# A change to a kernel

A Trainium2 kernel in raw Bass. Each change is traced through the code before it is run; then its result is given, and at the end why.

## The inputs

From the reference program:

~~~python
D_MODEL = 1024
BATCH = 1
SEQ = 512
DEPTH = 1
DEC_BATCH = 8
DEC_SEQ = 4
PAST_LEN = 4096
PAGE_SIZE = 128
RET_HEADS = 4
RET_DK = 128
RET_DV = 128
GLA_HEADS = 4
GLA_DK = 64
GLA_DV = 128
GLA_GATE_RANK = 16
GLA_GATE_TAU = 16.0
D_FF = 2816
CONV_WIDTH = 3
CHUNK = 64
ROPE_BASE = 10000.0
EPS = 1e-6
SPLIT_SIZES = (RET_HEADS * RET_DK, RET_HEADS * RET_DK, RET_HEADS * RET_DV, RET_HEADS * RET_DV,
               GLA_HEADS * GLA_DK, GLA_HEADS * GLA_DK, GLA_HEADS * GLA_DV, GLA_HEADS * GLA_DV,
               GLA_GATE_RANK, D_MODEL, D_MODEL)
D_IN = (2 * RET_HEADS * RET_DK + 2 * RET_HEADS * RET_DV + 2 * GLA_HEADS * GLA_DK
        + 2 * GLA_HEADS * GLA_DV + GLA_GATE_RANK + 2 * D_MODEL)
kernel_name = 'hybrid_retention_gla_convffn_step'
_drawn_inputs = setup_inputs
def setup_inputs(seed: int = 0) -> dict:
    key = jax.random.key(seed)
    ks = jax.random.split(key, 24)
    f32 = jnp.float32
    def nrm(k, shape, scale):
        return jax.random.normal(k, shape, f32) * scale
    def gain(k, shape):
        return 1.0 + 0.02 * jax.random.normal(k, shape, f32)
    return {
        'x_prompt': nrm(ks[0], (BATCH, SEQ, D_MODEL), 1.0),
        'x_sample': nrm(ks[1], (DEC_BATCH, DEC_SEQ, D_MODEL), 1.0),
        'state_ret': nrm(ks[2], (DEPTH, DEC_BATCH, RET_HEADS, RET_DK, RET_DV), 0.3),
        'state_gla': nrm(ks[3], (DEPTH, DEC_BATCH, GLA_HEADS, GLA_DK, GLA_DV), 0.3),
        'cache_conv': nrm(ks[4], (DEPTH, DEC_BATCH, CONV_WIDTH - 1, D_FF), 1.0),
        'ln1': gain(ks[5], (DEPTH, D_MODEL)),
        'w_in': nrm(ks[6], (DEPTH, D_MODEL, D_IN), D_MODEL ** -0.5),
        'w_gate_up': nrm(ks[7], (DEPTH, GLA_GATE_RANK, GLA_HEADS * GLA_DK), GLA_GATE_RANK ** -0.5),
        'b_gate_up': nrm(ks[8], (DEPTH, GLA_HEADS * GLA_DK), 0.1),
        'g_ret': gain(ks[9], (DEPTH, RET_HEADS * RET_DV)),
        'g_gla': gain(ks[10], (DEPTH, GLA_HEADS * GLA_DV)),
        'w_ret_out': nrm(ks[11], (DEPTH, RET_HEADS * RET_DV, D_MODEL), (RET_HEADS * RET_DV) ** -0.5),
        'w_gla_out': nrm(ks[12], (DEPTH, GLA_HEADS * GLA_DV, D_MODEL), (GLA_HEADS * GLA_DV) ** -0.5),
        'w_o': nrm(ks[13], (DEPTH, D_MODEL, D_MODEL), D_MODEL ** -0.5),
        'ln2': gain(ks[14], (DEPTH, D_MODEL)),
        'w_up': nrm(ks[15], (DEPTH, D_MODEL, 2 * D_FF), D_MODEL ** -0.5),
        'conv_w': nrm(ks[16], (DEPTH, CONV_WIDTH, D_FF), CONV_WIDTH ** -0.5),
        'conv_b': nrm(ks[17], (DEPTH, D_FF), 0.02),
        'w_down': nrm(ks[18], (DEPTH, D_FF, D_MODEL), D_FF ** -0.5),
        'ln_f': gain(ks[19], (D_MODEL,)),
    }
def setup_inputs(seed=0):
    import zlib
    import numpy as np
    out = dict(_drawn_inputs(seed))
    spreads = {}
    factors = {'g_ret': 8.0, 'g_gla': 8.0, 'ln2': 2.74, 'conv_b': 5.473, 'ln_f': 2.84}
    for name, (base, spread) in spreads.items():
        noise = np.random.default_rng([zlib.crc32(name.encode()), seed]).standard_normal(out[name].shape)
        drawn = base * np.exp(spread * noise) if base else spread * noise
        out[name] = __import__('jax').numpy.asarray(drawn.astype(out[name].dtype))
    for name, factor in factors.items():
        out[name] = (out[name] * factor).astype(out[name].dtype)
    return out
~~~

## The kernel

This version passes the check below. Parts that the changes do not touch are left out, as marked.

~~~python
from contextlib import ExitStack
import numpy as np
import concourse.bass as bass
from concourse import mybir
F32 = mybir.dt.float32
F32R = mybir.dt.float32r
U32 = mybir.dt.uint32
ALU = mybir.AluOpType
ACT = mybir.ActivationFunctionType
P = 128
D_MODEL, SEQ, DEC_BATCH, DEC_SEQ, PAST_LEN = 1024, 512, 8, 4, 4096
HEADS, RET_DK, DV, GLA_DK, RANK = 4, 128, 128, 64, 16
D_FF, CONV_WIDTH, CHUNK, EPS = 2816, 3, 64, 1e-6
NS = DEC_BATCH * DEC_SEQ
NT = SEQ + NS
HALF = NT // 2
NJ = SEQ // P
NC = SEQ // CHUNK
KD = D_MODEL // P
KF = D_FF // P
UC = 256
# ... lines 22 to 25 left out
HEAD_UNITS = [("gq", GQ), ("gk", GK), ("ga", GA), ("gv", GV), ("gv", GV + UC), ("rq", RQ), ("rq", RQ + UC),
              ("rk", RK), ("rk", RK + UC), ("rv", RV), ("rv", RV + UC), ("gg", GG), ("gg", GG + UC),
              ("rg", RG), ("rg", RG + UC)]
U_GATE = len(HEAD_UNITS)
# ... lines 30 to 36 stand in the diff
C2_DS, C2_QD, C2_TL, C2_TLS, C2_BM, C2_U, C2_U4, C2_N = 0, 128, 256, 272, 276, 284, 412, 444
def constants():
# ... lines 39 to 45 left out
    scale = RET_DK ** -0.5
# ... lines 47 to 70 left out
class Steps:
    def __init__(self, eng, sem):
        self.eng, self.sem, self.n, self.off = eng, sem, 0, 0
    def did(self, ins):
        ins.then_inc(self.sem, 1)
        self.n += 1
    def wait(self):
        self.eng.wait_ge(self.sem, self.off + self.n)
# ... lines 79 to 85 stand in the diff
    after = {
        (1, 0): [("vec",)], (1, 1): [("cache",)], (2, 1): [("sc",)], (3, 0): [("z",), ("zs",), ("la",)], (3, 1): [("v", 0)],
# ... lines 88 to 122 left out
def build(nc, A, O):
    USE = aux_uses()
# ... lines 125 to 127 left out
    T = NT * 4
    def at(name, shape, off, dt=F32):
        return nc.alloc_sbuf_tensor_at(name, shape, dt, offset=base + off)
    UB = KD * UC * 4
    raw = [at(f"raw{s}", [P, KD, UC], UB * s) for s in range(2)]
    whi = [at(f"whi{s}", [P, KD, UC], UB * (2 + s), F32R) for s in range(2)]
    wlo = [at(f"wlo{s}", [P, KD, UC], UB * (4 + s), F32R) for s in range(2)]
    o = 6 * UB
    resid = at("resid", [P, KD, NT], o)
# ... lines 137 to 145 stand in the diff
    o += (C1_N + NV) * 4
    rstd = at("rstd", [P, NT], o)
    rstd_col = at("rstd_col", [P, 8], o)
    R = o + T
# ... lines 150 to 204 left out
    pt = at("pt", [P, KF, 18], o)
# ... lines 206 to 217 left out
    rst = at("rst", [P, DV], vg_o + 6912)
    mhi = at("mhi", [P, KD, NT], R, F32R)
# ... lines 220 to 227 stand in the diff
    seqs = ext[:, 2 + SEQ:EXT].rearrange("p (b t) -> p b t", t=DEC_SEQ + 2)
    conv_seqs = cb[:, 2 + SEQ:EXT].rearrange("p (b t) -> p b t", t=DEC_SEQ + 2)[:, :, 0:DEC_SEQ]
# ... lines 230 to 236 stand in the diff
    ident = c1[:, C1_ID:C1_ID + P]
    ones = c1[:, C1_ONE:C1_ONE + P]
    eps = c1[:, C1_EPS:C1_EPS + 1]
    def vec(i):
        return vecs[:, i:i + 1]
    mm = ctx.enter_context(nc.psum_tensor("mm", [P, 4, 512], F32))
    ax = ctx.enter_context(nc.psum_tensor("ax", [P, 4, 512], F32))
    def slot(j):
        return mm[:, 2 * j:2 * j + 2, 0:HALF]
    def halves(t):
        return t.rearrange("p (a b) -> p a b", a=2)
    def bank(name, b):
        return ax[:, 2 * (USE[name] % 2) + b, :]
# ... lines 250 to 252 left out
    def sem(name):
        return ctx.enter_context(nc.semaphore(name))
    ln1_in = sem("ln1_in")
    c1_in, c2_in, vec_in, cache_in, rope_in, wg_in = map(sem, ("c1_in", "c2_in", "vec_in", "cache_in", "rope_in", "wg_in"))
    x_in = [sem(f"x_in{j}") for j in range(NJ + 1)]
    w0_in = [sem(f"w0_in{c}") for c in range(NJ)]
    landed = [sem(f"landed{s}") for s in range(2)]
    hi_ready, lo_ready = sem("hi_ready"), sem("lo_ready")
    hi0_part, lo0_part = sem("hi0_part"), sem("lo0_part")
    filled = [sem(f"filled{j}") for j in range(2)]
# ... lines 263 to 277 stand in the diff
    s0g_in, s0g_out, gst_out = map(sem, ("s0g_in", "s0g_out", "gst_out"))
# ... lines 279 to 286 left out
    rst_out = sem("rst_out")
# ... lines 288 to 301 stand in the diff
    FW = [n + 16 for n in F0]
    FU = [n + 4 for n in FW]
    FD = [n + KF for n in FU]
    def aux_wait_filled(eng, name):
        k = USE[name]
        eng.wait_ge(aux_filled[k % 2], k // 2 + 1)
    def aux_wait_drained(eng, name):
        k = USE[name]
        eng.wait_ge(aux_drained[k % 2], k // 2 + 1)
    def aux_take(eng, name):
        k = USE[name]
        if k >= 2:
            eng.wait_ge(aux_drained[k % 2], k // 2)
    def filled_sem(name):
        return aux_filled[USE[name] % 2]
    def drained_sem(name):
        return aux_drained[USE[name] % 2]
# ... lines 319 to 328 left out
        big, small = (vg, vgs) if h < HEADS else (vr, vrs)
# ... lines 330 to 332 left out
    def _(sp):
# ... lines 334 to 344 left out
        w_down = A["w_down"][0].rearrange("(k p) n -> p k n", p=P)
        w_ret = A["w_ret_out"][0].rearrange("(k p) n -> p k n", p=P)
        w_gla = A["w_gla_out"][0].rearrange("(k p) n -> p k n", p=P)
        def load(s, free, first, second, n1=4, n2=4):
            if free is not None:
                if not isinstance(free, int):
                    free = sp.snap(free)
                sp.wait_ge(lo_ready, free)
            sp.dma_start(raw[s][:, 0:n1, :], first).then_inc(landed[s], 16)
            sp.dma_start(raw[s][:, n1:n1 + n2, :], second).then_inc(landed[s], 16)
        def cols(w, c):
            return w[:, 0:4, bass.ds(c, UC)], w[:, 4:8, bass.ds(c, UC)]
        for u, (_, c) in enumerate(HEAD_UNITS[1:], 1):
# ... lines 358 to 369 left out
        with sp.Fori(1, 3) as it:
            for n in range(2):
                u = U_WO + n
                load(u % 2, it * 2 + (u - 3), *cols(w_o, it * 512 + (UC * n - 512)))
# ... lines 374 to 395 stand in the diff
        st = Steps(pool, pool_step)
        def spread(out, v3, v, h, ready, last_ready):
# ... lines 398 to 496 left out
        with pool.Fori(0, KF // 2) as i:
            for j in range(2):
# ... lines 499 to 502 left out
                pool.wait_ge(drained[j], i * 2 + FU[j] + 1)
                pool.wait_ge(ext_prev, t + 1)
                pool.tensor_copy(pt[:, bass.ds(t, 1), 0:2], ext[:, SEQ:SEQ + 2].unsqueeze(1)).then_inc(pool_step, 1)
                pool.tensor_copy(pt[:, bass.ds(t, 1), 2:18].rearrange("p o (b t) -> p o b t", t=2),
                                 seqs[:, :, DEC_SEQ:DEC_SEQ + 2].unsqueeze(1)).then_inc(ext_saved, 1)
# ... lines 508 to 513 stand in the diff
        pool.wait_ge(s0r_out[1], 32)
        pool.wait_ge(rst_out, 64)
    @block.scalar
    def _(act):
        st = Steps(act, act_step)
        def run(out, in_, func, done, **kw):
            return act.activation(out, in_, func, **kw).then_inc(done, 1)
        def hi(u, s, landed_count, slot_free=None):
            act.wait_ge(landed[s], landed_count - (32 if s == 0 else 0))
            if slot_free is not None:
                act.wait_ge(*slot_free)
            run(whi[s][:, :, :], raw[s][:, :, :], ACT.Copy, hi_ready)
# ... lines 526 to 528 left out
        def square(f, places):
            n = squares[0]
            if n > 1:
                act.wait_ge(acc_done, n - 1)
            run(places[n % 2][:, :], resid[:, f, :], ACT.Square, sq_done)
            squares[0] += 1
        squares = [0]
# ... lines 536 to 559 left out
                run(vecs[:, :], bank("vec", 0)[:, 0:NV], ACT.Copy, drained_sem("vec"))
# ... lines 561 to 691 left out
        with act.Fori(0, KF // 2) as i:
            for j in range(2):
# ... lines 694 to 696 left out
                if j == 1:
                    act.wait_ge(gelu_done, t)
                run(cb[:, 0:CONV], ext[:, 0:CONV], ACT.Identity, cb_first, scale=vecs[:, bass.ds(t + V_CW, 1)],
                    bias=vecs[:, bass.ds(t + V_CB, 1)])
                if j == 1:
# ... lines 702 to 781 stand in the diff
        act.dma_start(O[0][0].rearrange("(j p) d -> p j d", p=P)[:, j, :], y_nat[:, j, :]).then_inc(y_out_a, 16)
        act.wait_ge(y_out_a, 16)
    @block.vector
    def _(dve):
        st = Steps(dve, dve_step)
        def lo(u, s, count):
            dve.wait_ge(hi_ready, count)
            dve.tensor_tensor(wlo[s][:, :, :], raw[s][:, :, :], whi[s][:, :, :].bitcast(F32), ALU.subtract
                              ).then_inc(lo_ready, 1)
# ... lines 791 to 796 left out
        adds = [0]
        def add_square(out, places, first):
            n = adds[0]
            dve.wait_ge(sq_done, n + 1)
            if first:
                dve.tensor_copy(out[:, :], places[n % 2][:, :]).then_inc(acc_done, 1)
            else:
                dve.wait_ge(acc_done, n)
                dve.tensor_tensor(out[:, :], out[:, :], places[n % 2][:, :], ALU.add).then_inc(acc_done, 1)
            adds[0] += 1
# ... lines 807 to 1058 left out
        with dve.Fori(0, KF // 2) as i:
            st.off = i * 6
            for j in range(2):
# ... lines 1062 to 1077 left out
                dve.scalar_tensor_tensor(cb[:, 0:CONV], ext[:, 2:2 + CONV], vecs[:, bass.ds(t + (V_CW + 2 * KF), 1)],
                                         cb[:, 0:CONV], op0=ALU.mult, op1=ALU.add).then_inc(conv_done, 1)
            u = U_UP
            lo(u + 2, u % 2, i * 2 + (u + 3))
            for j in range(2):
# ... lines 1083 to 1119 stand in the diff
            if e == 0:
                ins.then_inc(last_rstd, 1)
            else:
# ... lines 1123 to 1141 stand in the diff
    def _(pe):
        def product(j, s, jj, ks, xh, xl, first=True, last=True, ready=None, banks=(0, 1)):
            for n, (kw, kx) in enumerate(ks):
# ... lines 1145 to 1147 left out
                wh, wl = whi[s][:, kw, c], wlo[s][:, kw, c]
                for m, (w, x) in enumerate(((wh, xh), (wh, xl), (wl, xh))):
                    for a in banks:
                        ins = pe.matmul(mm[:, 2 * j + a, 0:HALF], w, x[:, kx, HALF * a:HALF * (a + 1)],
# ... lines 1152 to 1154 left out
        def small(out, w, x, start=True, stop=True, done=None):
            ins = pe.matmul(out, w, x, start=start, stop=stop, skip_group_check=True)
            if done is not None:
                ins.then_inc(done, 1)
        def turn(out, in_, done=None):
            ins = pe.transpose(out, in_, ident[0:in_.shape[0], 0:in_.shape[0]])
            if done is not None:
                ins.then_inc(done, 1)
        def turn_tokens(name, src):
            aux_take(pe, name)
            for j in range(NJ):
                turn(bank(name, 0)[:, P * j:P * (j + 1)], src[:, P * j:P * (j + 1)])
            turn(bank(name, 1)[0:NS, 0:P], src[:, SEQ:NT], filled_sem(name))
# ... lines 1168 to 1220 left out
                turn(bank("vec", 0)[:, 0:NV], vrow[:, :], filled_sem("vec"))
# ... lines 1222 to 1391 left out
        def up(i, first=False):
# ... lines 1393 to 1397 left out
            for n in range(2):
                u = U_UP + n
                pe.wait_ge(lo_ready, i * 2 + (u + 1))
                for j in range(2):
                    pe.wait_ge(drained[j], i * 2 + (FU[j] + n))
                    product(j, u % 2, j, every, nhi, nlo, ready=ready if first and n == 0 and j == 0 else None
                            ).then_inc(filled[j], 1)
# ... lines 1405 to 1476 stand in the diff
OUTPUTS = [(1, SEQ, D_MODEL), (DEC_BATCH, DEC_SEQ, D_MODEL), (1, 1, HEADS, RET_DK, DV), (1, DEC_BATCH, HEADS, RET_DK, DV),
           (1, 1, HEADS, GLA_DK, DV), (1, DEC_BATCH, HEADS, GLA_DK, DV), (1, 1, CONV_WIDTH - 1, D_FF),
           (1, DEC_BATCH, CONV_WIDTH - 1, D_FF)]
# ... lines 1480 to 1492 left out
~~~

## The check

Each version is built for the chip and then run in the instruction-level simulator with its race detector on. The run must end, and the outputs must be finite and agree with the reference within bounds. A version can fail by a data race, a semaphore race, a deadlock, NaN or inf, wrong values, a read of memory that it has not written, or a refusal by the build. The simulator fills memory that was never written with NaN and refuses most reads of bytes that still belong to an earlier tile.

## Change 1, to the kernel above

~~~diff
--- before.py
+++ after.py
@@ -30,7 +30,9 @@
 U_WO = U_GATE + 12
 U_UP = U_WO + 4
 U_DOWN = U_UP + KF
-U_END = U_DOWN + 12
+KH = KF // 2
+MD = 4
+PARTS = 7 * MD
 V_LN1, V_LN2, V_LNF, V_GRET, V_GGLA, V_CW, V_CB = 0, 8, 16, 24, 28, 32, 32 + 3 * KF
 NV = V_CB + KF
 C1_ID, C1_ONE, C1_EPS, C1_N = 0, 128, 256, 264
@@ -79,7 +81,8 @@
 def aux_uses():
     names = ["ln1", ("x", NJ)] + [("x", j) for j in range(NJ)]
     names += [s[0] if len(s) == 1 and s[0] in ("rstd1", "vec", "cache") else s for s in middle_order() if s[0] in PSUM_STEPS]
-    names += ["rstd2"] + [("tail", i) for i in range(3)] + [("y", m) for m in range(KD - 2)] + [("ye", 0), ("ye", 1)]
+    names += ["rstd2"] + [("tail", i) for i in range(3)] + [("y", f) for f in range(MD)]
+    names += [("ya", 0), ("ya", 1)] + [("yb", f) for f in range(MD, KD)]
     return {n: k for k, n in enumerate(names)}
 PSUM_STEPS = ("rstd1", "vec", "cache", "v", "z", "zs", "b", "kt", "gs", "gt", "gu", "gx", "go", "gw", "gn", "rk", "rs0", "rs1", "ro", "rw", "rp", "rn")
 def middle_order():
@@ -137,9 +140,15 @@
     a0 = o + KD * T
     nhi = at("nhi", [P, KD, NT], a0, F32R)
     nlo = at("nlo", [P, KD, NT], a0 + KD * T, F32R)
-    y_nat = at("y_nat", [P, NJ, D_MODEL], a0)
-    y_smp = at("y_smp", [NS, D_MODEL], a0 + NJ * D_MODEL * 4)
-    tail_nat = at("tail_nat", [18, D_FF], a0 + (NJ + 1) * D_MODEL * 4)
+    y_nat = at("y_nat", [P, NJ, D_MODEL], 0)
+    AB = KH * P * 4
+    chain = [at(f"chain{m}", [P, KH, P], (UB, 0, a0, a0 + AB)[m]) for m in range(MD)]
+    ring = [at(f"ring{i}", [P, KH, P], a0 + (2 + i) * AB) for i in range(3)]
+    dhi = [at(f"dhi{s}", [P, KH, P], UB * (2 + s), F32R) for s in range(2)]
+    dlo = [at(f"dlo{s}", [P, KH, P], UB * (4 + s), F32R) for s in range(2)]
+    tail_nat = at("tail_nat", [P, 8 * P], a0 + 5 * AB)
+    y_smp = at("y_smp", [NS, D_MODEL], a0 + 5 * AB)
+    assert a0 + 5 * AB + D_MODEL * 4 + T <= a0 + 2 * KD * T
     o = a0 + 2 * KD * T
     c1 = at("c1", [P, C1_N], o)
     vecs = at("vecs", [P, NV], o + C1_N * 4)
@@ -220,8 +229,12 @@
     mlo = at("mlo", [P, KD, NT], R + KD * T, F32R)
     gsig = at("gsig", [P, 4, NT], vr_o)
     assert R + 2 * KD * T <= vr_o
-    ghi = at("ghi", [P, KF, NT], R, F32R)
-    glo = at("glo", [P, KF, NT], R + KF * T, F32R)
+    gact = at("gact", [P, KF, NT], R)
+    BB = KH * HALF * 4
+    bhi = [at(f"bhi{s}", [P, KH, HALF], R + KF * T + 2 * s * BB, F32R) for s in range(2)]
+    blo = [at(f"blo{s}", [P, KH, HALF], R + KF * T + (2 * s + 1) * BB, F32R) for s in range(2)]
+    first2 = at("first2", [P, KH, P], R + KF * T + 3 * BB)
+    finx = at("finx", [P, MD, 2 * P], R + KF * T + 2 * BB)
     f = R + 2 * KF * T
     ext = at("ext", [P, EXT], f)
     cb = at("cb", [P, EXT], f + 2272)
@@ -230,7 +243,7 @@
     gl = [at(f"gl{i}", [P, NT], f + 4544 + i * T) for i in range(2)]
     assert f + 4544 + 2 * T <= o
     facc = at("facc", [P, NT], f)
-    osq = [at("osq0", [P, NT], f + 3 * T), at("osq1", [P, NT], a0 + (NJ + 1) * D_MODEL * 4 + D_FF * 4)]
+    osq = [at("osq0", [P, NT], f + 3 * T), at("osq1", [P, NT], a0 + 5 * AB + D_MODEL * 4)]
     fin = [at(f"fin{i}", [P, NT], f + (1 + i) * T) for i in range(2)]
     ysil = [at(f"ysil{i}", [P, NT], C + i * T if i < HEADS else R + (8 + (2, 0, 3, 1)[i - HEADS]) * T)
             for i in range(2 * HEADS)]
@@ -263,15 +276,22 @@
     drained = [sem(f"drained{j}") for j in range(2)]
     aux_filled = [sem(f"aux_filled{j}") for j in range(2)]
     aux_drained = [sem(f"aux_drained{j}") for j in range(2)]
-    down_part = sem("down_part")
+    part_done, part_added = sem("part_done"), sem("part_added")
+    chain_in = [sem(f"chain_in{m}") for m in range(MD)]
+    chain_add = [sem(f"chain_add{m}") for m in range(MD)]
+    ring_in = [sem(f"ring_in{i}") for i in range(3)]
+    ring_add = [sem(f"ring_add{i}") for i in range(3)]
+    first2_in = sem("first2_in")
+    b_hi, b_lo, b_low, t_ready = map(sem, ("b_hi", "b_lo", "b_low", "t_ready"))
+    finx_ready = sem("finx_ready")
     act_step, dve_step, pool_step = sem("act_step"), sem("dve_step"), sem("pool_step")
     n_hi, n_lo = sem("n_hi"), sem("n_lo")
     x_kept = sem("x_kept")
     sq8_done, acc1_done = sem("sq8_done"), sem("acc1_done")
     sq_done, acc_done = sem("sq_done"), sem("acc_done")
     rstd_ready = sem("rstd_ready")
-    last_sq, last_fin, last_acc, last_sums, last_roots, last_rstd = map(
-        sem, ("last_sq", "last_fin", "last_acc", "last_sums", "last_roots", "last_rstd"))
+    last_sq, last_sums, last_roots, last_rstd = map(sem, ("last_sq", "last_sums", "last_roots", "last_rstd"))
+    finb_ready = sem("finb_ready")
     ones_row, masks_clear = sem("ones_row"), sem("masks_clear")
     z_abs, ln_done, la_ready = sem("z_abs"), sem("ln_done"), sem("la_ready")
     b_gap, decays, qkd_ready = sem("b_gap"), sem("decays"), sem("qkd_ready")
@@ -288,14 +308,38 @@
     silu_done, y_prod, y_hi, y_lo = map(sem, ("silu_done", "y_prod", "y_hi", "y_lo"))
     gate_done, m_sum, m_hi, m_lo = map(sem, ("gate_done", "m_sum", "m_hi", "m_lo"))
     ext_prev, ext_saved = sem("ext_prev"), sem("ext_saved")
-    cb_first, conv_done, gelu_done, gl_scaled, g_hi, g_lo = map(
-        sem, ("cb_first", "conv_done", "gelu_done", "gl_scaled", "g_hi", "g_lo"))
+    cb_first, conv_done, gelu_done, gl_scaled = map(sem, ("cb_first", "conv_done", "gelu_done", "gl_scaled"))
     fin_ready, conv_out, y_done, y_done_a, y_out, y_out_a = map(
         sem, ("fin_ready", "conv_out", "y_done", "y_done_a", "y_out", "y_out_a"))
     block = ctx.enter_context(nc.Block())
     HALVES = (slice(0, HALF), slice(HALF, NT))
     PAIR = (slice(0, GLA_DK), slice(GLA_DK, P))
-    LAST = (KD - 2, KD - 1)
+    LOWER, UPPER = slice(0, KH), slice(KH, KF)
+    PIECES = (slice(0, 4), slice(4, 8), slice(8, KH))
+    B_OF = ((LOWER, HALVES[1]), (LOWER, HALVES[1]), (LOWER, HALVES[0]), (LOWER, HALVES[1]),
+            (UPPER, HALVES[1]), (UPPER, HALVES[0]), (UPPER, HALVES[1]))
+    T_OF = {1: 0, 2: 3, 3: 6, 6: 9}
+    LOW = ((b_lo, KH), (b_lo, KH + 3), (b_lo, KH + 6), (b_low, 3), (b_low, 6), (b_lo, KH + 9), (b_lo, KH + 12))
+    SQUARES = ((16, 4, 0), (17, 5, 0), (18, 6, 0), (19, 7, 0), (20, 0, 1), (21, 1, 1), (21, 0, 0), (22, 2, 1), (22, 1, 0),
+               (23, 3, 1), (23, 2, 0), (24, 3, 0), (25, 4, 1), (25, 5, 1), (26, 6, 1))
+    def b_piece(p, i):
+        ks, t = B_OF[p]
+        return slice(ks.start + PIECES[i].start, ks.start + PIECES[i].stop), t
+    def ring_part(z):
+        return (4, 16, 24)[z // MD] + z % MD
+    def source(u):
+        p, m = divmod(u, MD)
+        if p in (1, 4, 6):
+            z = u - (4, 16, 24)[(1, 4, 6).index(p)] + MD * (1, 4, 6).index(p)
+            i, n = z % 3, 16 * (z // 3 + 1)
+            return ring[i], ((ring_add[i], n) if p == 1 else (ring_in[i], n))
+        if u == 2:
+            return first2, (first2_in, 16)
+        if p == 0:
+            return chain[m], (chain_in[m], 16)
+        return chain[m], (chain_add[m], 16 * (2, 3, 5).index(p) + 16)
+    def added(f, h):
+        return ((21 + f, 17 + f), (16, 21 + f))[f >= MD][h]
     def fills(j, u):
         return u + 1 if j == 1 or u < 2 else u
     F0 = [fills(j, U_GATE - 1) for j in range(2)]
@@ -374,22 +418,40 @@
         with sp.Fori(1, KF // 2 + 1) as it:
             load(U_UP % 2, it * 2 + (U_UP - 3), *cols(w_up, it * UC - UC))
             load((U_UP + 1) % 2, it * 2 + (U_UP - 2), *cols(w_up, it * UC + (D_FF - UC)))
-        with sp.Fori(1, 3) as it:
-            for n in range(6):
-                u, q, part = U_DOWN + n, n // 3, n % 3
-                c = bass.ds(it * 512 + (UC * q - 512), UC)
-                k0, n2 = 8 * part, 4 if part < 2 else 2
-                load(u % 2, it * 6 + (u - 7), w_down[:, k0:k0 + 4, c], w_down[:, k0 + 4:k0 + 4 + n2, c], 4, n2)
-        aux_wait_drained(sp, ("tail", 2))
-        sp.dma_start(O[6][0, 0], tail_nat[0:2, :]).then_inc(conv_out, 16)
-        sp.dma_start(O[7][0].rearrange("b r d -> (b r) d"), tail_nat[2:18, :]).then_inc(conv_out, 16)
+        def block(kh, mh, m):
+            return w_down[:, KH * kh:KH * (kh + 1), P * (MD * mh + m):P * (MD * mh + m + 1)]
+        for m in range(2):
+            w = block(0, 0, m)
+            sp.wait_ge(lo_ready, U_DOWN - 1 + m)
+            sp.dma_start(chain[m][:, 0:6, :], w[:, 0:6, :]).then_inc(landed[1 - m], 16)
+            sp.dma_start(chain[m][:, 6:KH, :], w[:, 6:KH, :]).then_inc(landed[1 - m], 16)
+        sp.dma_start(first2[:, :, :], block(0, 0, 2)).then_inc(first2_in, 16)
+        def ring_load(z):
+            if z >= 3:
+                sp.wait_ge(lo_ready, U_DOWN + ring_part(z - 3) + 1)
+            sp.dma_start(ring[z % 3][:, :, :], block(1, 0 if 4 <= z < 8 else 1, z % MD)).then_inc(ring_in[z % 3], 16)
+        for j in range(2):
+            sp.wait_ge(filled[j], FD[j])
+        sp.dma_start(chain[3][:, :, :], block(0, 0, 3)).then_inc(chain_in[3], 16)
+        ring_load(0)
+        sp.dma_start(chain[2][:, :, :], block(0, 0, 2)).then_inc(chain_in[2], 16)
+        ring_load(1)
+        ring_load(2)
+        for i in range(3):
+            aux_wait_drained(sp, ("tail", i))
+            c, r = slice(8 * P * i, min(8 * P * (i + 1), D_FF)), 32 * i
+            n = c.stop - c.start
+            sp.dma_start(O[6][0, 0][:, c], tail_nat[r:r + 2, 0:n]).then_inc(conv_out, 16)
+            sp.dma_start(O[7][0].rearrange("b r d -> (b r) d")[:, c], tail_nat[r + 2:r + 18, 0:n]).then_inc(conv_out, 16)
+        for z in range(3, 12):
+            ring_load(z)
         yp = O[0][0].rearrange("(j p) d -> p j d", p=P)
         for j in range(NJ - 1):
             sp.wait_ge(y_done, j + 1)
             sp.dma_start(yp[:, j, :], y_nat[:, j, :]).then_inc(y_out, 16)
         sp.wait_ge(y_done, NJ)
         sp.dma_start(O[1].rearrange("b t d -> (b t) d"), y_smp[:, :]).then_inc(y_out, 16)
-        sp.wait_ge(conv_out, 32)
+        sp.wait_ge(conv_out, 96)
         sp.wait_ge(y_out, 16 * NJ)
     @block.gpsimd
     def _(pool):
@@ -508,6 +570,68 @@
             for j in range(2):
                 pool.wait_ge(gelu_done, i * 2 + j + 1)
                 pool.tensor_tensor(gl[j][:, :], gl[j][:, :], rstd[:, :], ALU.mult).then_inc(gl_scaled, 1)
+        w_down = A["w_down"][0].rearrange("(k p) n -> p k n", p=P)
+        def add_block(dst, kh, mh, m, done):
+            pool.dma_start(dst[:, :, :], w_down[:, KH * kh:KH * (kh + 1), P * (MD * mh + m):P * (MD * mh + m + 1)],
+                           accum_op=ALU.add).then_inc(done, 16)
+        def chain_step(p, m):
+            if p == 0 and m == 2:
+                pool.wait_ge(chain_in[2], 16)
+            else:
+                pool.wait_ge(lo_ready, U_DOWN + MD * p + m + 1)
+            if p > 0:
+                pool.wait_ge(chain_add[m], 16 if p == 2 else 32)
+            add_block(chain[m], *{0: (0, 1), 2: (1, 1), 3: (1, 0)}[p], m, chain_add[m])
+        def ring_step(z):
+            pool.wait_ge(ring_in[z % 3], 16 * (z // 3 + 1))
+            add_block(ring[z % 3], 0, 1, z, ring_add[z % 3])
+        def combine(p, i, a, b, op):
+            n = T_OF[p] + i
+            if n > 0:
+                pool.wait_ge(t_ready, n)
+            c = PIECES[i]
+            a, b = (gact[:, ks.start + c.start:ks.start + c.stop, t] for ks, t in (a, b))
+            pool.tensor_tensor(gact[:, b_piece(p, i)[0], b_piece(p, i)[1]], a, b, op).then_inc(t_ready, 1)
+        def low_piece(p, i):
+            pool.wait_ge(b_hi, KH + 3 * (p - 1) + i + 1)
+            k, t = b_piece(p, i)
+            pool.tensor_tensor(blo[p % 2][:, PIECES[i], :], gact[:, k, t], bhi[p % 2][:, PIECES[i], :].bitcast(F32),
+                               ALU.subtract).then_inc(b_low, 1)
+            pool.wait_ge(b_low, 3 * (p - 3) + i + 1)
+        pool.wait_ge(b_lo, KH)
+        chain_step(0, 0)
+        for i in range(3):
+            combine(1, i, B_OF[2], B_OF[0], ALU.subtract)
+        chain_step(0, 1)
+        ring_step(0)
+        ring_step(1)
+        chain_step(0, 2)
+        ring_step(2)
+        for j in range(2):
+            pool.wait_ge(drained[j], FD[j])
+        combine(2, 0, B_OF[5], B_OF[2], ALU.subtract)
+        chain_step(0, 3)
+        combine(2, 1, B_OF[5], B_OF[2], ALU.subtract)
+        combine(2, 2, B_OF[5], B_OF[2], ALU.subtract)
+        ring_step(3)
+        for i in range(3):
+            pool.wait_ge(b_lo, KH + i + 1)
+            combine(3, i, B_OF[1], B_OF[5], ALU.subtract)
+        pool.wait_ge(t_ready, 9)
+        for p in (2, 3):
+            for i in range(3):
+                low_piece(p + 1, i)
+                chain_step(p, i)
+            chain_step(p, 3)
+        for i in range(3):
+            combine(6, i, B_OF[3], B_OF[4], ALU.add)
+        pool.wait_ge(t_ready, 12)
+        pool.wait_ge(part_done, 24)
+        for i in range(MD):
+            f = MD + i
+            pool.wait_ge(part_added, added(f, 0))
+            pool.tensor_scalar(finx[:, i, :], resid[:, f, 0:2 * P], vec(V_LNF + f), None, ALU.mult).then_inc(finx_ready, 1)
+            pool.wait_ge(finx_ready, i + 1)
         pool.wait_ge(gst_out, 32)
         pool.wait_ge(s0g_out, 32)
         pool.wait_ge(s0r_out[0], 32)
@@ -702,80 +826,104 @@
                     u = U_UP
                     hi(u + 2, u % 2, i * 32 + 32 * (u // 2 + 2), (filled[1], i * 2 + FU[1] + 1))
                 act.wait_ge(conv_done, t + 2)
+                act.wait_ge(drained[j], i * 2 + FU[j])
                 st.did(act.activation(gl[j][:, 0:SEQ], cb[:, 0:SEQ], ACT.Gelu))
                 run(gl[j][:, SEQ:NT].rearrange("p (b t) -> p b t", t=DEC_SEQ), conv_seqs, ACT.Gelu, gelu_done)
-            for j in range(2):
-                t = i * 2 + j
-                if j == 1:
-                    u = U_UP + 1
-                    hi(u + 2, u % 2, i * 32 + 32 * (u // 2 + 2), (filled[1], i * 2 + FU[1] + 2))
-                act.wait_ge(drained[j], i * 2 + FU[j] + 2)
-                run(ghi[:, bass.ds(t, 1), :].rearrange("p o t -> p (o t)"), gl[j][:, :], ACT.Copy, g_hi)
+            u = U_UP + 1
+            hi(u + 2, u % 2, i * 32 + 32 * (u // 2 + 2), (filled[1], i * 2 + FU[1] + 2))
+            act.wait_ge(drained[0], i * 2 + FU[0] + 2)
+            run(bhi[0][:, bass.ds(i, 1), :], gact[:, bass.ds(i, 1), HALVES[1]], ACT.Copy, b_hi)
         st.n += 2 * (KF // 2 - 1)
-        def tail_rows():
-            for i in range(3):
-                aux_wait_filled(act, ("tail", i))
-                t0, n = 8 * i, min(8, KF - 8 * i)
-                b = 2 * (USE[("tail", i)] % 2)
-                run(tail_nat[:, P * t0:P * (t0 + n)], ax[0:18, b:b + 2, :].rearrange("p a b -> p (a b)")[:, 0:P * n],
-                    ACT.Copy, drained_sem(("tail", i)))
-        def y_rows(*tiles):
-            for f in tiles:
-                aux_wait_filled(act, ("y", f))
-                st.did(act.activation(y_nat[:, :, P * f:P * (f + 1)], bank(("y", f), 0).rearrange("p (j c) -> p j c", j=NJ),
-                                      ACT.Copy))
-                run(y_smp[:, P * f:P * (f + 1)], bank(("y", f), 1)[0:NS, 0:P], ACT.Copy, drained_sem(("y", f)))
-        for q in range(4):
-            for part in range(3):
-                u = U_DOWN + 3 * q + part
-                if part == 2 and q < 3:
-                    for j in range(2):
-                        f = 2 * q + j
-                        act.wait_ge(drained[j], FD[j] + q + 1)
-                        if f >= 2:
-                            aux_wait_filled(act, ("y", f - 2))
-                        run(fin[j][:, :], resid[:, f, :], ACT.Copy, fin_ready, scale=vec(V_LNF + f))
-                        square(f, osq)
-                if (q, part) == (0, 0):
-                    tail_rows()
-                if u + 2 < U_END:
-                    after = ((down_part, 2 * q + 1), (down_part, 2 * q + 2), (filled[1], FD[1] + q + 1))[part]
-                    hi(u + 2, u % 2, 32 * (u // 2 + 2), after)
-                if part == 0 and q > 0:
-                    y_rows(2 * q - 2, 2 * q - 1)
-                if (q, part) == (3, 1):
-                    st.did(act.activation(rstd_col[:, NJ + 1:NJ + 2], eps, ACT.Sqrt))
-        def last_tile(e, j):
-            act.wait_ge(drained[j], FD[j] + 4 + e)
-            if e == 0:
-                act.wait_ge(acc_done, 2 * KD - 3 + j)
-                aux_wait_filled(act, ("y", KD - 4 + j))
-            t = HALVES[e]
-            run(osq[j][:, t], resid[:, LAST[j], t], ACT.Square, last_sq)
-            run(fin[j][:, t], resid[:, LAST[j], t], ACT.Copy, last_fin, scale=vec(V_LNF + LAST[j]))
-        def last_rows(e):
-            name, b = ("ye", e), mm[:, e, :]
-            act.wait_ge(last_sums, e + 1)
-            run(rstd_col[:, 2 * e:2 * e + 2], b[:, 2 * e:2 * e + 2], ACT.Sqrt, last_roots, scale=1.0 / D_MODEL, bias=eps)
-            if e == 1:
-                run(rstd_col[0:NS, NJ:NJ + 1], b[0:NS, NJ:NJ + 1], ACT.Sqrt, last_roots, scale=1.0 / D_MODEL,
-                    bias=eps[0:NS])
+        def tail_rows(i):
+            aux_wait_filled(act, ("tail", i))
+            n = min(8, KF - 8 * i)
+            b = 2 * (USE[("tail", i)] % 2)
+            run(tail_nat[32 * i:32 * i + 18, 0:P * n], ax[0:18, b:b + 2, :].rearrange("p a b -> p (a b)")[:, 0:P * n],
+                ACT.Copy, drained_sem(("tail", i)))
+        def high_part(u):
+            w, there = source(u)
+            act.wait_ge(*there)
+            act.wait_ge(part_done, u - 1)
+            run(dhi[(U_DOWN + u) % 2][:, :, :], w[:, :, :], ACT.Copy, hi_ready)
+        def high_piece(p, i):
+            if p in T_OF:
+                act.wait_ge(t_ready, T_OF[p] + i + 1)
+            if p >= 2:
+                act.wait_ge(part_done, MD * (p - 1))
+            k, t = b_piece(p, i)
+            run(bhi[p % 2][:, PIECES[i], :], gact[:, k, t], ACT.Copy, b_hi)
+        def square_half(f, h):
+            n = squares[0]
+            act.wait_ge(part_added, added(f, h))
+            act.wait_ge(acc_done, n - 1)
+            run(osq[n % 2][:, HALVES[h]], resid[:, f, HALVES[h]], ACT.Square, sq_done)
+            squares[0] += 1
+        def turned(name, rows, smp=None):
             aux_wait_filled(act, name)
-            out = y_nat[:, 2 * e:2 * e + 2, P * LAST[0]:].rearrange("p j (f c) -> p f j c", f=2)
-            ins = act.activation(out, bank(name, 0).rearrange("p (f j c) -> p f j c", f=2, j=2), ACT.Copy)
-            if e == 0:
-                ins.then_inc(drained_sem(name), 1)
+            if smp is None:
+                run(*rows, ACT.Copy, drained_sem(name))
             else:
-                st.did(ins)
-                run(y_smp[:, P * LAST[0]:], bank(name, 1)[0:NS, 0:2 * P], ACT.Copy, drained_sem(name))
-        last_tile(0, 0)
-        last_tile(0, 1)
-        last_tile(1, 0)
-        last_rows(0)
-        last_tile(1, 1)
-        last_rows(1)
+                st.did(act.activation(*rows, ACT.Copy))
+                run(*smp, ACT.Copy, drained_sem(name))
+        def y_rows(f):
+            c = slice(P * f, P * (f + 1))
+            j = 0 if f < MD else 2
+            name = ("y", f) if f < MD else ("yb", f)
+            turned(name, (y_nat[:, j:, c], bank(name, 0)[:, 0:P * (NJ - j)].rearrange("p (j c) -> p j c", c=P)),
+                   (y_smp[:, c], bank(name, 1)[0:NS, 0:P]))
+        for u in range(PARTS):
+            p, m = divmod(u, MD)
+            if u + 2 < PARTS:
+                high_part(u + 2)
+            if u < 3:
+                high_piece(1, u)
+            elif (u + 1) % MD < 3 and (u + 1) // MD + 1 < 7:
+                high_piece((u + 1) // MD + 1, (u + 1) % MD)
+            if u < 2:
+                for i in ((0, 1), (2,))[u]:
+                    tail_rows(i)
+            for step, f, h in SQUARES:
+                if step == u:
+                    square_half(f, h)
+            if 20 <= u < 24:
+                f = u - 20
+                act.wait_ge(part_added, added(f, 0))
+                if f >= 2:
+                    aux_wait_filled(act, ("y", f - 2))
+                run(fin[f % 2][:, :], resid[:, f, :], ACT.Copy, fin_ready, scale=vec(V_LNF + f))
+            if u == 21:
+                act.wait_ge(lo_ready, U_DOWN + 22)
+                act.wait_ge(conv_out, 96)
+            if 21 <= u < 25:
+                y_rows(u - 21)
+            if u == 24:
+                st.did(act.activation(rstd_col[:, NJ + 1:NJ + 2], eps, ACT.Sqrt))
+            if u == 25:
+                for f in (4, 5):
+                    aux_wait_filled(act, ("y", f - 2))
+                    run(fin[f % 2][:, 2 * P:NT], resid[:, f, 2 * P:NT], ACT.Copy, finb_ready, scale=vec(V_LNF + f))
+                for q in range(2):
+                    c = P * (MD + 2 * q)
+                    turned(("ya", q), (y_nat[:, 0:2, c:c + 2 * P].rearrange("p j (f c) -> p f j c", f=2),
+                                       bank(("ya", q), 0).rearrange("p (f j c) -> p f j c", f=2, j=2)))
+                act.wait_ge(last_sums, 1)
+                run(rstd_col[:, 0:2], mm[:, 0, 0:2], ACT.Sqrt, last_roots, scale=1.0 / D_MODEL, bias=eps)
+            if u == 26:
+                y_rows(4)
+                run(fin[0][:, 2 * P:NT], resid[:, 6, 2 * P:NT], ACT.Copy, finb_ready, scale=vec(V_LNF + 6))
+                y_rows(5)
+        act.wait_ge(part_added, PARTS)
+        act.wait_ge(acc_done, squares[0] - 1)
+        run(osq[squares[0] % 2][:, HALVES[1]], resid[:, 7, HALVES[1]], ACT.Square, last_sq)
+        run(fin[1][:, 2 * P:NT], resid[:, 7, 2 * P:NT], ACT.Copy, finb_ready, scale=vec(V_LNF + 7))
+        y_rows(6)
+        act.wait_ge(last_sums, 2)
+        run(rstd_col[:, 2:4], mm[:, 1, 2:4], ACT.Sqrt, last_roots, scale=1.0 / D_MODEL, bias=eps)
+        run(rstd_col[0:NS, NJ:NJ + 1], mm[0:NS, 1, NJ:NJ + 1], ACT.Sqrt, last_roots, scale=1.0 / D_MODEL, bias=eps[0:NS])
+        y_rows(7)
         act.wait_ge(last_rstd, 2)
-        aux_wait_drained(act, ("ye", 1))
+        aux_wait_drained(act, ("yb", 6))
+        aux_wait_drained(act, ("yb", 7))
         j = NJ - 1
         run(y_nat[:, j, :], y_nat[:, j, :], ACT.Copy, y_done_a, scale=rstd_col[:, j:j + 1])
         act.wait_ge(y_done_a, 1)
@@ -1083,37 +1231,60 @@
                 t = i * 2 + j
                 dve.wait_ge(gl_scaled, t + 1)
                 dve.wait_ge(filled[j], i * 2 + FU[j] + 2)
-                dve.tensor_tensor(halves(gl[j][:, :]), slot(j), halves(gl[j][:, :]), ALU.mult).then_inc(drained[j], 1)
-                if j == 1:
-                    u = U_UP + 1
-                    lo(u + 2, u % 2, i * 2 + (u + 3))
-                dve.wait_ge(drained[j], i * 2 + FU[j] + 2)
-                dve.wait_ge(g_hi, t + 1)
-                dve.tensor_tensor(glo[:, bass.ds(t, 1), :].rearrange("p o t -> p (o t)"), gl[j][:, :],
-                                  ghi[:, bass.ds(t, 1), :].rearrange("p o t -> p (o t)").bitcast(F32), ALU.subtract
-                                  ).then_inc(g_lo, 1)
+                dve.tensor_tensor(gact[:, bass.ds(t, 1), :].rearrange("p o (a b) -> p (o a) b", a=2), slot(j),
+                                  halves(gl[j][:, :]), ALU.mult).then_inc(drained[j], 1)
+                if j == 0:
+                    dve.wait_ge(drained[0], i * 2 + FU[0] + 2)
+                    dve.wait_ge(b_hi, i + 1)
+                    dve.tensor_tensor(blo[0][:, bass.ds(i, 1), :], gact[:, bass.ds(i, 1), HALVES[1]],
+                                      bhi[0][:, bass.ds(i, 1), :].bitcast(F32), ALU.subtract).then_inc(b_lo, 1)
+            u = U_UP + 1
+            lo(u + 2, u % 2, i * 2 + (u + 3))
         st.off, st.n = 0, st.n + 6 * (KF // 2 - 1)
-        for q in range(4):
-            for part in range(3):
-                u = U_DOWN + 3 * q + part
-                if part == 2 and q < 3:
-                    for j in range(2):
-                        f = 2 * q + j
-                        dve.wait_ge(filled[j], FD[j] + q + 1)
-                        dve.tensor_tensor(halves(resid[:, f, :]), slot(j), halves(resid[:, f, :]), ALU.add
-                                          ).then_inc(drained[j], 1)
-                        add_square(facc, osq, f == 0)
-                if u + 2 < U_END:
-                    lo(u + 2, u % 2, u + 3)
-        def last_tile(e, j):
-            t = HALVES[e]
-            dve.wait_ge(filled[j], FD[j] + 4 + e)
-            dve.tensor_tensor(resid[:, LAST[j], t], mm[:, 2 * j + e, 0:HALF], resid[:, LAST[j], t], ALU.add
-                              ).then_inc(drained[j], 1)
-        def last_squares(e):
-            dve.wait_ge(last_sq, 2 * e + 1)
-            dve.wait_ge(acc_done, 2 * KD - 2)
-            dve.tensor_tensor(facc[:, HALVES[e]], facc[:, HALVES[e]], osq[0][:, HALVES[e]], ALU.add).then_inc(last_acc, 1)
+        def add_part(u):
+            p, m = divmod(u, MD)
+            dve.wait_ge(part_done, u + 1)
+            if u > 0:
+                dve.wait_ge(part_added, u)
+            b = (mm, ax, ax, mm, ax, mm, mm)[p][:, m, 0:HALF]
+            r1, r2 = resid[:, m, :], resid[:, MD + m, :]
+            h0, h1 = HALVES
+            if p in (0, 4):
+                ins = dve.tensor_tensor(r1[:, h1], b, r1[:, h1], ALU.add)
+            elif p == 1:
+                st.did(dve.tensor_tensor(r1[:, h0], r1[:, h0], b, ALU.subtract))
+                ins = dve.tensor_tensor(r2[:, h0], b, r2[:, h0], ALU.add)
+            elif p in (2, 3):
+                if p == 3:
+                    st.did(dve.tensor_tensor(r1[:, h0], b, r1[:, h0], ALU.add))
+                ins = dve.tensor_tensor(halves(r2), halves(r2), b.unsqueeze(1).to_broadcast([P, 2, HALF]), ALU.subtract)
+            elif p == 5:
+                ins = dve.tensor_tensor(r1[:, h0], b, r1[:, h0], ALU.add)
+            else:
+                ins = dve.tensor_tensor(r2[:, h1], b, r2[:, h1], ALU.add)
+            ins.then_inc(part_added, 1)
+        def low_part(u):
+            w, _ = source(u)
+            s = (U_DOWN + u) % 2
+            dve.wait_ge(hi_ready, U_DOWN + u + 1)
+            dve.tensor_tensor(dlo[s][:, :, :], w[:, :, :], dhi[s][:, :, :].bitcast(F32), ALU.subtract).then_inc(lo_ready, 1)
+        def low_piece(p, i):
+            if p == 1:
+                dve.wait_ge(lo_ready, U_DOWN + 3)
+            dve.wait_ge(b_hi, KH + 3 * (p - 1) + i + 1)
+            k, t = b_piece(p, i)
+            dve.tensor_tensor(blo[p % 2][:, PIECES[i], :], gact[:, k, t], bhi[p % 2][:, PIECES[i], :].bitcast(F32),
+                              ALU.subtract).then_inc(b_lo, 1)
+        def add_half(h):
+            n = adds[0]
+            dve.wait_ge(sq_done, n + 1)
+            t = HALVES[h]
+            if n in (KD, KD + 4):
+                dve.tensor_copy(facc[:, t], osq[n % 2][:, t]).then_inc(acc_done, 1)
+            else:
+                dve.wait_ge(acc_done, n)
+                dve.tensor_tensor(facc[:, t], facc[:, t], osq[n % 2][:, t], ALU.add).then_inc(acc_done, 1)
+            adds[0] += 1
         def factors(e):
             dve.wait_ge(last_roots, 1 if e == 0 else 3)
             ins = dve.reciprocal(rstd_col[:, 2 * e:2 * e + 2], rstd_col[:, 2 * e:2 * e + 2])
@@ -1123,19 +1294,27 @@
                 st.did(ins)
                 dve.reciprocal(rstd_col[0:NS, NJ:NJ + 1], rstd_col[0:NS, NJ:NJ + 1]).then_inc(last_rstd, 1)
             dve.wait_ge(last_rstd, e + 1)
-            aux_wait_drained(dve, ("ye", e))
         def scale_rows(y, col):
             dve.tensor_scalar(y, y, col, None, ALU.mult).then_inc(y_done, 1)
-        last_tile(0, 0)
-        last_tile(0, 1)
-        last_squares(0)
-        last_tile(1, 0)
-        last_squares(1)
-        factors(0)
-        scale_rows(y_nat[:, 0, :], rstd_col[:, 0:1])
-        last_tile(1, 1)
-        scale_rows(y_nat[:, 1, :], rstd_col[:, 1:2])
+        for u in range(PARTS):
+            add_part(u)
+            if u + 2 < PARTS:
+                low_part(u + 2)
+            p, i = (1, u) if u < 3 else ((u + 1) // MD + 1, (u + 1) % MD)
+            if i < 3 and p in (1, 2, 5, 6):
+                low_piece(p, i)
+            for step, f, h in SQUARES:
+                if step == u:
+                    add_half(h)
+            if u == 26:
+                factors(0)
+                for q in range(2):
+                    aux_wait_drained(dve, ("ya", q))
+                for j in range(2):
+                    scale_rows(y_nat[:, j, :], rstd_col[:, j:j + 1])
         factors(1)
+        for f in (6, 7):
+            aux_wait_drained(dve, ("yb", f))
         scale_rows(y_nat[:, 2, :], rstd_col[:, 2:3])
         scale_rows(y_smp[:, :], rstd_col[0:NS, NJ:NJ + 1])
     @block.tensor
@@ -1405,72 +1584,85 @@
         up(0, first=True)
         with pe.Fori(1, KF // 2) as i:
             up(i)
-        def turn_out(*tiles):
-            for f in tiles:
-                pe.wait_ge(fin_ready, f + 1)
-                turn_tokens(("y", f), fin[f % 2])
-        for q in range(4):
-            for part in range(3):
-                u, k0 = U_DOWN + 3 * q + part, 8 * part
-                ks = [(k, k0 + k) for k in range(min(8, KF - k0))]
-                pe.wait_ge(lo_ready, u + 1)
-                if (q, part) == (3, 2):
-                    continue
-                for j in range(2):
-                    if part == 0:
-                        pe.wait_ge(drained[j], FD[j] + q)
-                    ready = (lambda kx: pe.wait_ge(g_lo, kx + 1)) if q == 0 and j == 0 else None
-                    ins = product(j, u % 2, j, ks, ghi, glo, first=part == 0, last=part == 2, ready=ready)
-                    if part == 2:
-                        ins.then_inc(filled[j], 1)
-                    elif j == 1:
-                        ins.then_inc(down_part, 1)
-                if part == 0 and q > 0:
-                    turn_out(2 * q - 2, 2 * q - 1)
-                if part == 0 and q == 0:
-                    pe.wait_ge(ext_saved, KF)
-                    for i in range(3):
-                        name = ("tail", i)
-                        aux_take(pe, name)
-                        for t in range(8 * i, min(8 * i + 8, KF)):
-                            m = t - 8 * i
-                            turn(bank(name, m // 4)[0:18, P * (m % 4):P * (m % 4 + 1)], pt[:, t, :],
-                                 filled_sem(name) if t == min(8 * i + 8, KF) - 1 else None)
-        def last_product(e, j):
-            product(j, (U_END - 1) % 2, j, [(k, 16 + k) for k in range(KF - 16)], ghi, glo, first=False, banks=(e,)
-                    ).then_inc(filled[j], 1)
-        def last_sum(e):
-            pe.wait_ge(drained[0], FD[0] + 4 + e)
-            pe.wait_ge(last_acc, e + 1)
-            for n, sq in enumerate((facc, osq[1])):
-                if n == 1:
-                    pe.wait_ge(last_sq, 2 * e + 2)
-                for j in (2 * e, 2 * e + 1):
-                    done = last_sums if e == 0 and n == 1 and j == 1 else None
-                    small(mm[:, e, j:j + 1], sq[:, P * j:P * (j + 1)], ones[:, 0:1], start=n == 0 and j == 2 * e,
-                          stop=n == 1, done=done)
-                if e == 1:
-                    small(mm[0:NS, e, NJ:NJ + 1], sq[:, SEQ:NT], ones[:, 0:1], start=False, stop=n == 1,
-                          done=last_sums if n == 1 else None)
-        def last_turn(e):
-            name = ("ye", e)
-            pe.wait_ge(last_fin, 2 * e + 2)
+        def part(u):
+            p, m = divmod(u, MD)
+            s = (U_DOWN + u) % 2
+            pe.wait_ge(lo_ready, U_DOWN + u + 1)
+            if m == 0:
+                pe.wait_ge(*LOW[p])
+            if p == 0:
+                pe.wait_ge(drained[m // 2], FD[m // 2])
+            elif p == 1:
+                for i in range(3):
+                    aux_wait_drained(pe, ("tail", i))
+            else:
+                pe.wait_ge(part_added, u + 1 - MD * (1, 3, 2, 2, 1)[p - 2])
+            b = (mm, ax, ax, mm, ax, mm, mm)[p][:, m, 0:HALF]
+            for k in range(KH):
+                wh, wl, xh, xl = dhi[s][:, k, :], dlo[s][:, k, :], bhi[p % 2][:, k, :], blo[p % 2][:, k, :]
+                for n, (w, x) in enumerate(((wh, xh), (wh, xl), (wl, xh))):
+                    ins = pe.matmul(b, w, x, start=k == 0 and n == 0 and p != 3, stop=k == KH - 1 and n == 2,
+                                    skip_group_check=True)
+            ins.then_inc(part_done, 1)
+        def turn_tail(i):
+            name = ("tail", i)
+            aux_take(pe, name)
+            for t in range(8 * i, min(8 * i + 8, KF)):
+                m = t - 8 * i
+                turn(bank(name, m // 4)[0:18, P * (m % 4):P * (m % 4 + 1)], pt[:, t, :],
+                     filled_sem(name) if t == min(8 * i + 8, KF) - 1 else None)
+        def turn_early(q):
+            name = ("ya", q)
+            pe.wait_ge(finx_ready, 2 * q + 2)
             aux_take(pe, name)
             for f in range(2):
                 for t in range(2):
-                    turn(bank(name, 0)[:, P * (2 * f + t):P * (2 * f + t + 1)], fin[f][:, P * (2 * e + t):P * (2 * e + t + 1)],
-                         filled_sem(name) if e == 0 and (f, t) == (1, 1) else None)
+                    turn(bank(name, 0)[:, P * (2 * f + t):P * (2 * f + t + 1)], finx[:, 2 * q + f, P * t:P * (t + 1)],
+                         filled_sem(name) if f and t else None)
+        def turn_late(f):
+            name = ("yb", f)
+            pe.wait_ge(finb_ready, f - MD + 1)
+            aux_take(pe, name)
+            for t in range(2):
+                turn(bank(name, 0)[:, P * t:P * (t + 1)], fin[f % 2][:, P * (2 + t):P * (3 + t)])
+            turn(bank(name, 1)[0:NS, 0:P], fin[f % 2][:, SEQ:NT], filled_sem(name))
+        def sums(e, sq, start, stop):
+            for j in (2 * e, 2 * e + 1):
+                small(mm[:, e, j:j + 1], sq[:, P * j:P * (j + 1)], ones[:, 0:1], start=start and j == 2 * e, stop=stop,
+                      done=last_sums if e == 0 and j == 1 else None)
             if e == 1:
-                for f in range(2):
-                    turn(bank(name, 1)[0:NS, P * f:P * (f + 1)], fin[f][:, SEQ:NT], filled_sem(name) if f else None)
-        last_product(0, 0)
-        last_product(0, 1)
-        last_product(1, 0)
-        last_sum(0)
-        last_turn(0)
-        last_product(1, 1)
-        last_sum(1)
-        last_turn(1)
+                small(mm[0:NS, e, NJ:NJ + 1], sq[:, SEQ:NT], ones[:, 0:1], start=False, stop=stop,
+                      done=last_sums if stop else None)
+        for u in range(PARTS):
+            part(u)
+            if u == 0:
+                pe.wait_ge(ext_saved, KF)
+                turn_tail(0)
+                turn_tail(1)
+            elif u == 1:
+                turn_tail(2)
+            elif 21 <= u < 25:
+                f = u - 21
+                pe.wait_ge(fin_ready, f + 1)
+                if f == 0:
+                    pe.wait_ge(part_added, 20)
+                turn_tokens(("y", f), fin[f % 2])
+            elif u == 25:
+                turn_early(0)
+                turn_early(1)
+                pe.wait_ge(acc_done, KD + 12)
+                pe.wait_ge(part_added, 25)
+                sums(0, facc, True, True)
+            elif u == 26:
+                turn_late(4)
+                turn_late(5)
+        turn_late(6)
+        pe.wait_ge(acc_done, KD + 15)
+        pe.wait_ge(part_added, 26)
+        sums(1, facc, True, False)
+        pe.wait_ge(last_sq, 1)
+        sums(1, osq[(KD + 15) % 2], False, True)
+        turn_late(7)
     ctx.close()
 INPUTS = ["x_prompt", "x_sample", "state_ret", "state_gla", "cache_conv", "ln1", "w_in", "w_gate_up", "b_gate_up",
           "g_ret", "g_gla", "w_ret_out", "w_gla_out", "w_o", "ln2", "w_up", "conv_w", "conv_b", "w_down", "ln_f"]
~~~

### Trace

1. The diff in order.
   - Constants: `KH = 11`, `MD = 4`, `PARTS = 28`. `U_END` is gone. `U_DOWN` = 31 + 22 = 53.
   - `aux_uses` gets y0..y3, ya0, ya1, yb4..yb7.
   - SBUF: `chain`, `ring`, `dhi`, `dlo`, `gact`, `bhi`, `blo`, `first2`, `finx`; `y_nat` and `osq1` move.
   - New semaphores and tables: `B_OF`, `T_OF`, `LOW`, `SQUARES`, `added`.
   - SP: weight blocks, ring loads, and tail stores in three pieces.
   - Pool: accumulating DMAs, combinations, `finx`.
   - ACT, DVE and PE: the down product as 28 parts, then the final norm by halves.

2. Space. `AB` = 5632, so 5·AB + 4096 + 2176 = 34432 against 2·8·2176 = 34816: fits. `BB` = 11968 and 4·BB = 47872 = `KF*T`, exactly the old `glo` area. `finx` takes 4096 bytes inside `bhi[1]`; `first2` takes 5632 inside `blo[1]`.

3. Does the changed arithmetic still give the product? Write L and U for the lower and upper k rows, with 0 and 1 for the token halves. `combine` gives p1 = L0−L1, p2 = U0−L0, p3 = L0−L1−U0, p6 = L0−L1−U0+U1. The weights by p are W00, W01+W11, W00+W01, W00+W01+W11, W10, the sum of all four, and W11. The mm banks hold P0+P3 at p=3 (`start=... and p != 3`). Rows r1 half 0: −P1+P0+P3+P5 = W00·L0+W10·U0. Rows r1 half 1: P0+P4 = W00·L1+W10·U1. Rows r2 half 0: P1−P2−P0−P3 = W01·L0+W11·U0. Rows r2 half 1: −P2−P0−P3+P6 = W01·L1+W11·U1. All four are right. By the Trainium skill's PSUM page, a matmul without the first flag adds where the bit is set; only p=0 wrote those columns since the last clear, so the accumulation holds.

4. Are units 53 and 54 loaded in the right layout? `chain[0]` lies at UB (raw1), 53 % 2 = 1, and `landed[1]` gets 32; `chain[1]` is raw0. The flat split of `raw[s]` puts the first 5632 bytes into `whi[s]`, which is `dhi[s]`. The tail of raw holds old loaded weights, written bytes. Closed.

5. Can a bank be overwritten before it is added? `part_added` waits are u+1−4·(1,3,2,2,1): p=2 waits for p=1, p=3 for p=0, p=4 for p=2, p=5 for p=3, p=6 for p=5. Each is the last user of that bank. y0 takes ax after `part_added` ≥ 20, the end of p=4. Closed.

6. Operand slots. `high_piece` for p≥2 waits `part_done` 4(p−1), the end of p−2. `blo[1]` at p=1 waits `lo_ready` 56, so `first2` has been read. `combine(1)` waits `b_lo` 11; `combine(3)` waits `b_lo` 12+i; `combine(6)` follows the `b_low` waits. No gap.

7. Accumulating DMAs. Chain 0 is added after `lo_ready` 54, 62 and 66, each with the preceding `chain_add` count. Ring: z=0 load 16, add 16, read, z=3 load after `lo_ready` 58. Pool issues them, as the skill's DMA page requires for accumulation. `source(7)`: z=3, `ring_add[0]` ≥ 32, met by z=0 and z=3.

8. Is there a cycle near the end? PE at u=25 wants `finx_ready` 4, `acc_done` 20 and `part_added` 25. Pool needs `part_done` 24. ACT at u=25 wants `part_added` 26 for (5,1), given by part 25, which PE issued before its waits. DVE reaches `factors(0)` at u=26, after ACT's u=25 roots. No cycle.

9. Squares by half. `squares` starts at 8. Entries n=8..11 are tiles 4..7 half 0; n=12 is (0, half 1), matching the copy at `KD + 4`. Then n=13 (1,1), 14 (0,0), 15 (2,1), 16 (1,0), 17 (3,1), 18 (2,0), 19 (3,0), 20 (4,1), 21 (5,1), 22 (6,1). So `facc[:, 0:272]` is complete over all eight tiles at `acc_done` 20, and `facc[:, 272:544]` lacks tile 7 at 23.

10. Who supplies tile 7 half 1? ACT runs `run(osq[squares[0] % 2][:, HALVES[1]], resid[:, 7, HALVES[1]], ACT.Square, last_sq)` with squares = 23, so `osq[1][:, 272:544]`. PE then calls `sums(1, osq[(KD + 15) % 2], False, True)`. Inside, j = 2 and 3 read `sq[:, P * j:P * (j + 1)]`: columns 256..383 and 384..511, then 512..543. The read starts at 256, the write at 272.

11. What lies in `osq[1][:, 256:272]` at that time? Odd n with half 0 are 9, 11 and 19; the last is n=19, the square of tile 3. n=21 touches only 272..543. No line printed clears the 16 columns, and `facc[:, 256:272]` already contains tile 3 and tile 7. PE therefore adds the square of tile 3 a second time for tokens 256..271. The removed code filled `osq[1]` in both halves with the last tile, so its read from 256 was sound.

12. Size. Tile 3 is 128 of 1024 features, so the sum grows by about one eighth and the reciprocal root falls by about 6 % for 16 prompt tokens. `rstd_col[:, 2:3]` scales all 1024 outputs of rows 0..15 of `y_nat[:, 2, :]`. The values are finite and the bytes were written and ordered, so neither NaN nor a race arises. `ln_f` times 2.84 makes the absolute error larger.

13. Output buffers. `y_nat` over chains 0 and 1: ACT waits `lo_ready` 75, after unit 21 was split. `y_smp` over `tail_nat`: `conv_out` 96, six stores of 16. Both close.

14. Weighing. The added synchronisation checked holds, and the product identity holds. The column mismatch 256 against 272 is certain on every schedule and makes 16 output rows about 6 % too small. The remaining doubt is whether the bounds admit that and whether an unprinted line matters. The forecast is wrong values.

Verdict before the run: it gives wrong values (chance of passing: 10 in 100).

### Result

The version read memory that it had not written, or went out of bounds.

~~~text
RuntimeError: Attempt to read data for sbuf tensor raw1_50 (id: 7) accessed memory that's potentially conflicting with
  - chain0_59 (line 133, 
~~~

## Trying a fix

The message, cut after "line 133,", refuses a read of `raw1` over `chain0` bytes. SP writes unit 53 through `chain[0]` at `UB`, and `chain[1]` likewise covers `raw0`. But ACT's last `hi(u + 2, ...)` and DVE's `lo` in the FFN loop read `raw[s]`. Step 4 compared addresses and missed this tensor ownership. The reverse slip follows: that loop writes `whi`/`wlo`, and `part(0)` and `part(1)` read `dhi`/`dlo`. Both names must be one allocation. Views of `raw`, `whi` and `wlo` do this, and those of `raw` also serve Pool's accumulations, whereas loading through `raw` alone would move the conflict there. Steps 10 and 11's independent fault is mended too: Pool zeroes columns 256 to 271 of `osq[1]` after `acc_done` 20, and PE waits for it.

~~~diff
--- before.py
+++ after.py
@@ -143,8 +143,10 @@
     y_nat = at("y_nat", [P, NJ, D_MODEL], 0)
     AB = KH * P * 4
-    chain = [at(f"chain{m}", [P, KH, P], (UB, 0, a0, a0 + AB)[m]) for m in range(MD)]
+    def blocks(t):
+        return t[:, :, :].rearrange("p k c -> p (k c)")[:, 0:KH * P].rearrange("p (k c) -> p k c", c=P)
+    chain = [blocks(raw[1]), blocks(raw[0])] + [at(f"chain{m}", [P, KH, P], a0 + (m - 2) * AB) for m in range(2, MD)]
     ring = [at(f"ring{i}", [P, KH, P], a0 + (2 + i) * AB) for i in range(3)]
-    dhi = [at(f"dhi{s}", [P, KH, P], UB * (2 + s), F32R) for s in range(2)]
-    dlo = [at(f"dlo{s}", [P, KH, P], UB * (4 + s), F32R) for s in range(2)]
+    dhi = [blocks(t) for t in whi]
+    dlo = [blocks(t) for t in wlo]
     tail_nat = at("tail_nat", [P, 8 * P], a0 + 5 * AB)
     y_smp = at("y_smp", [NS, D_MODEL], a0 + 5 * AB)
@@ -633,4 +635,6 @@
             pool.tensor_scalar(finx[:, i, :], resid[:, f, 0:2 * P], vec(V_LNF + f), None, ALU.mult).then_inc(finx_ready, 1)
             pool.wait_ge(finx_ready, i + 1)
+        pool.wait_ge(acc_done, KD + 12)
+        pool.memset(osq[(KD + 15) % 2][:, 2 * P:HALF], 0.0).then_inc(finx_ready, 1)
         pool.wait_ge(gst_out, 32)
         pool.wait_ge(s0g_out, 32)
@@ -1662,4 +1666,5 @@
         sums(1, facc, True, False)
         pe.wait_ge(last_sq, 1)
+        pe.wait_ge(finx_ready, MD + 1)
         sums(1, osq[(KD + 15) % 2], False, True)
         turn_late(7)
~~~

The views occupy the same first 5632 bytes of each 8192-byte buffer, so addresses and loads stay while ownership agrees. Pool's clear follows DVE's last read of those 16 columns, and later ACT writes begin at 272. The fifth `finx_ready` follows the four counted by `turn_early`. No cycle is seen, because `acc_done` 20 needs nothing from the clear. Remaining risks are AP handling by the accumulating DMA and a later fault hidden by the early stop; passing is more likely than not. Chance of passing: 66 in 100.

The patched version passed the check.

The message shows one refused read, of `raw1` over `chain0`, and does not name the reading instruction; that `whi` and `wlo` under `dhi` and `dlo` would be refused too is read from the code. The run shows only that the check refuses nothing once the views and the clear are both in; it was not run on a chip. The views leave addresses, order and waits as they were, so they only quiet the check. The `memset` changes the sum and its waits order it. The patch gives up no part of the change.

## Why change 1 failed

The deciding rule is the check's own, from its text and the message: most reads of bytes last written through one tensor are refused when made through another tensor laid over them. Before the change, the units that the FFN loop prepared were loaded, split and multiplied under the same names `raw`, `whi` and `wlo`, so the rule held.

By the code a chip would not be harmed at this point. ACT waits on `landed`, the split is elementwise over contiguous bytes, and the stale tail is never used.

The double count in `osq[1]` has a rule of its own: a sum must read only columns that belong to its operand, or zeros in the rest. The removed code met it by filling both halves with the last tile. Unlike the refused read, this one would alter values on a chip as well; how far was not measured.

The trace in hindsight. Step 4 went wrong. It noted that "`chain[0]` lies at UB (raw1)" and closed with "written bytes". It checked layout, counts and initialisation and took physical bytes to be enough; following unit 53 by name from load to read would have shown the refusal before the run. Step 2 counted space only and did not ask this either.

The fault of steps 10 to 12 recounts correctly, but the first run stopped before it could show. Step 12's 6 % on 16 of 512 prompt rows was not shown to exceed the bounds, which are not printed; step 14 called the version wrong on that alone. Its forecast of wrong values was not the result: the run stopped at the refused read, before any output could be compared.

To carry over. When a change places a new named tensor on the bytes of an old one, follow each handover unit by name: most reads through one name of bytes last written through the other are refused here, even when addresses, layout and waits all agree.
